# Splitting the triangular-inverse level loop of the delta rule into two head pairs on separate PSUM banks

A Trainium2 kernel in raw Bass, reviewed for correctness before it was run.

## The reference

~~~python
import jax, jax.numpy as jnp
from jax import lax
import numpy as np
D_MODEL = 1024
BATCH = 1
SEQ = 1024
DEPTH = 1
DEC_BATCH = 8
DEC_SEQ = 16
PAST_LEN = 128
CHUNK = 64
W_A = 512
CONV_A_WIDTH = 3
N_HEADS = 4
HEAD_K = 128
HEAD_V = 128
W_QK = N_HEADS * HEAD_K
W_VV = N_HEADS * HEAD_V
W_QKV = 2 * W_QK + W_VV
CONV_QKV_WIDTH = 4
D_FF = 4 * D_MODEL
IN_SIZES = (W_A, W_A, W_A, W_QKV, W_VV, N_HEADS, N_HEADS, D_MODEL, D_MODEL)
IN_WIDTH = 3 * W_A + W_QKV + W_VV + 2 * N_HEADS + 2 * D_MODEL
EPS = 1e-6
kernel_name = "hybrid_stream_gconv_gdn_step"
def _in_offsets():
    offs, acc = [], 0
    for s in IN_SIZES[:-1]:
        acc += s
        offs.append(acc)
    return offs
def rmsnorm(x, g):
    xf = x.astype(jnp.float32)
    y = xf * lax.rsqrt(jnp.mean(xf * xf, axis=-1, keepdims=True) + EPS)
    return (y * g.astype(jnp.float32)).astype(x.dtype)
def l2norm(x):
    xf = x.astype(jnp.float32)
    return xf * lax.rsqrt(jnp.sum(xf * xf, axis=-1, keepdims=True) + EPS)
def causal_conv(x, buf, w):
    width = w.shape[0]
    L = x.shape[1]
    xp = jnp.concatenate([buf.astype(x.dtype), x], axis=1)
    y = xp[:, 0:L] * w[0]
    for i in range(1, width):
        y = y + xp[:, i:i + L] * w[i]
    return y, xp[:, xp.shape[1] - (width - 1):]
def gated_delta_rule(q, k, v, beta, g, S0, chunk):
    Bn, L, H, K = q.shape
    V = v.shape[-1]
    N = L // chunk
    f32 = jnp.float32
    def blk(t):
        t = t.astype(f32).reshape((Bn, N, chunk, H) + t.shape[3:])
        return jnp.moveaxis(t, 3, 1)
    q, k, v, beta, g = blk(q), blk(k), blk(v), blk(beta), blk(g)
    gc = jnp.cumsum(g, axis=-1)
    incl = jnp.tril(jnp.ones((chunk, chunk), dtype=bool))
    strict = jnp.tril(jnp.ones((chunk, chunk), dtype=bool), k=-1)
    diff = gc[..., :, None] - gc[..., None, :]
    decay = jnp.exp(jnp.where(incl, diff, -jnp.inf))
    kk = jnp.einsum('bhnik,bhnjk->bhnij', k, k)
    A = jnp.where(strict, kk * decay * beta[..., :, None], 0.0)
    eye = jnp.eye(chunk, dtype=f32)
    rhs = jnp.concatenate([v * beta[..., None], k * (beta * jnp.exp(gc))[..., None]], axis=-1)
    sol = lax.linalg.triangular_solve(eye + A, rhs, left_side=True, lower=True,
                                      unit_diagonal=True)
    w_v, w_k = sol[..., :V], sol[..., V:]
    P = jnp.einsum('bhnik,bhnjk->bhnij', q, k) * decay
    q_g = q * jnp.exp(gc)[..., None]
    k_t = k * jnp.exp(gc[..., -1:] - gc)[..., None]
    g_last = jnp.exp(gc[..., -1])
    def step(S, inp):
        wv, wk, Pb, qg, kt, gl = inp
        U = wv - jnp.einsum('bhck,bhkv->bhcv', wk, S)
        o = jnp.einsum('bhck,bhkv->bhcv', qg, S) + jnp.einsum('bhcd,bhdv->bhcv', Pb, U)
        S = S * gl[..., None, None] + jnp.einsum('bhck,bhcv->bhkv', kt, U)
        return S, o
    xs = tuple(jnp.moveaxis(t, 2, 0) for t in (w_v, w_k, P, q_g, k_t, g_last))
    S_fin, o = lax.scan(step, S0.astype(f32), xs)
    o = jnp.transpose(o, (1, 0, 3, 2, 4)).reshape(Bn, L, H, V)
    return o, S_fin
def hybrid_layer(x, buf_a, buf_qkv, S0, chunk, norm1_g, w_in, conv_a_w, w_a_out,
                 conv_qkv_w, a_log, dt_bias, onorm_g, w_b_out, w_o, norm2_g, w_up, w_down):
    Bn, L, _ = x.shape
    xn = rmsnorm(x, norm1_g)
    proj = xn @ w_in
    b_a, c_a, x_a, qkv, z, beta_raw, a_raw, gate_a, gate_b = jnp.split(proj, _in_offsets(), axis=-1)
    u, new_buf_a = causal_conv(c_a * x_a, buf_a, conv_a_w)
    y_a = (b_a * u) @ w_a_out
    qkv_c, new_buf_qkv = causal_conv(qkv, buf_qkv, conv_qkv_w)
    qkv_c = jax.nn.silu(qkv_c)
    q, k, v = jnp.split(qkv_c, [W_QK, 2 * W_QK], axis=-1)
    q = l2norm(q.reshape(Bn, L, N_HEADS, HEAD_K)) * (HEAD_K ** -0.5)
    k = l2norm(k.reshape(Bn, L, N_HEADS, HEAD_K))
    v = v.reshape(Bn, L, N_HEADS, HEAD_V).astype(jnp.float32)
    beta = jax.nn.sigmoid(beta_raw.astype(jnp.float32))
    g = -jnp.exp(a_log.astype(jnp.float32)) * jax.nn.softplus(
        a_raw.astype(jnp.float32) + dt_bias.astype(jnp.float32))
    o, S_new = gated_delta_rule(q, k, v, beta, g, S0, chunk)
    o = rmsnorm(o, onorm_g) * jax.nn.silu(z.reshape(Bn, L, N_HEADS, HEAD_V).astype(jnp.float32))
    y_b = o.reshape(Bn, L, W_VV).astype(x.dtype) @ w_b_out
    mixed = jax.nn.sigmoid(gate_a) * y_a + jax.nn.sigmoid(gate_b) * y_b
    h = x + mixed @ w_o
    f = jnp.square(jax.nn.relu(rmsnorm(h, norm2_g) @ w_up)) @ w_down
    return h + f, new_buf_a, new_buf_qkv, S_new
def run_trunk(x, bufs_a, bufs_qkv, Ss, chunk, norm1_g, w_in, conv_a_w, w_a_out,
              conv_qkv_w, a_log, dt_bias, onorm_g, w_b_out, w_o, norm2_g, w_up, w_down,
              final_g):
    na, nq, ns = [], [], []
    for l in range(DEPTH):
        x, ba, bq, S = hybrid_layer(x, bufs_a[l], bufs_qkv[l], Ss[l], chunk, norm1_g[l], w_in[l],
                                    conv_a_w[l], w_a_out[l], conv_qkv_w[l], a_log[l], dt_bias[l],
                                    onorm_g[l], w_b_out[l], w_o[l], norm2_g[l], w_up[l], w_down[l])
        na.append(ba)
        nq.append(bq)
        ns.append(S)
    return rmsnorm(x, final_g), jnp.stack(na), jnp.stack(nq), jnp.stack(ns)
def setup_inputs(seed: int = 0) -> dict:
    key = jax.random.key(seed)
    ks = jax.random.split(key, 24)
    f32 = jnp.float32
    nrm = lambda k, s, sc: jax.random.normal(k, s, f32) * sc
    dt = jnp.exp(jax.random.uniform(ks[10], (DEPTH, N_HEADS), f32, np.log(1e-3), np.log(1e-1)))
    return {
        "x_prompt": nrm(ks[0], (BATCH, SEQ, D_MODEL), 1.0),
        "x_sample": nrm(ks[1], (DEC_BATCH, DEC_SEQ, D_MODEL), 1.0),
        "state_conv_a": nrm(ks[2], (DEPTH, DEC_BATCH, CONV_A_WIDTH - 1, W_A), 1.0),
        "state_conv_qkv": nrm(ks[3], (DEPTH, DEC_BATCH, CONV_QKV_WIDTH - 1, W_QKV), 1.0),
        "state_delta": nrm(ks[4], (DEPTH, DEC_BATCH, N_HEADS, HEAD_K, HEAD_V), HEAD_K ** -0.5),
        "norm1_g": 1.0 + nrm(ks[5], (DEPTH, D_MODEL), 0.02),
        "w_in": nrm(ks[6], (DEPTH, D_MODEL, IN_WIDTH), D_MODEL ** -0.5),
        "conv_a_w": nrm(ks[7], (DEPTH, CONV_A_WIDTH, W_A), CONV_A_WIDTH ** -0.5),
        "w_a_out": nrm(ks[8], (DEPTH, W_A, D_MODEL), W_A ** -0.5),
        "conv_qkv_w": nrm(ks[9], (DEPTH, CONV_QKV_WIDTH, W_QKV), CONV_QKV_WIDTH ** -0.5),
        "a_log": jnp.log(jax.random.uniform(ks[11], (DEPTH, N_HEADS), f32, 1.0, 16.0)),
        "dt_bias": dt + jnp.log(-jnp.expm1(-dt)),
        "onorm_g": 1.0 + nrm(ks[12], (DEPTH, HEAD_V), 0.02),
        "w_b_out": nrm(ks[13], (DEPTH, W_VV, D_MODEL), W_VV ** -0.5),
        "w_o": nrm(ks[14], (DEPTH, D_MODEL, D_MODEL), D_MODEL ** -0.5),
        "norm2_g": 1.0 + nrm(ks[15], (DEPTH, D_MODEL), 0.02),
        "w_up": nrm(ks[16], (DEPTH, D_MODEL, D_FF), D_MODEL ** -0.5),
        "w_down": nrm(ks[17], (DEPTH, D_FF, D_MODEL), D_FF ** -0.5),
        "final_g": 1.0 + nrm(ks[18], (D_MODEL,), 0.02),
    }
def reference(x_prompt, x_sample, state_conv_a, state_conv_qkv, state_delta, norm1_g, w_in,
              conv_a_w, w_a_out, conv_qkv_w, a_log, dt_bias, onorm_g, w_b_out, w_o, norm2_g,
              w_up, w_down, final_g):
    nb = x_prompt.shape[0]
    zero_a = jnp.zeros((DEPTH, nb, CONV_A_WIDTH - 1, W_A), x_prompt.dtype)
    zero_qkv = jnp.zeros((DEPTH, nb, CONV_QKV_WIDTH - 1, W_QKV), x_prompt.dtype)
    zero_S = jnp.zeros((DEPTH, nb, N_HEADS, HEAD_K, HEAD_V), jnp.float32)
    y_prompt, p_a, p_qkv, p_S = run_trunk(
        x_prompt, zero_a, zero_qkv, zero_S, CHUNK, norm1_g, w_in, conv_a_w, w_a_out,
        conv_qkv_w, a_log, dt_bias, onorm_g, w_b_out, w_o, norm2_g, w_up, w_down, final_g)
    y_sample, s_a, s_qkv, s_S = run_trunk(
        x_sample, state_conv_a, state_conv_qkv, state_delta, x_sample.shape[1], norm1_g, w_in,
        conv_a_w, w_a_out, conv_qkv_w, a_log, dt_bias, onorm_g, w_b_out, w_o, norm2_g, w_up,
        w_down, final_g)
    return (y_prompt, y_sample,
            p_a.astype(state_conv_a.dtype), p_qkv.astype(state_conv_qkv.dtype),
            p_S.astype(state_delta.dtype),
            s_a.astype(state_conv_a.dtype), s_qkv.astype(state_conv_qkv.dtype),
            s_S.astype(state_delta.dtype))
_drawn_inputs = setup_inputs
def setup_inputs(seed=0):
    import zlib
    import numpy as np
    out = dict(_drawn_inputs(seed))
    spreads = {}
    factors = {'onorm_g': 8.0, 'norm2_g': 3.423, 'final_g': 2.896}
    for name, (base, spread) in spreads.items():
        noise = np.random.default_rng([zlib.crc32(name.encode()), seed]).standard_normal(out[name].shape)
        drawn = base * np.exp(spread * noise) if base else spread * noise
        out[name] = __import__('jax').numpy.asarray(drawn.astype(out[name].dtype))
    for name, factor in factors.items():
        out[name] = (out[name] * factor).astype(out[name].dtype)
    return out
~~~

## The kernel before

This version passed the check below.

Parts that the change does not touch are left out, as marked.

~~~python
from contextlib import ExitStack
import numpy as np
import concourse.bass as bass
from concourse import mybir
ACT = mybir.ActivationFunctionType
ALU = mybir.AluOpType
F32 = mybir.dt.float32
F32R = mybir.dt.float32r
P = 128
D = 1024
KD = D // P
ROWS_P, STREAMS, SLEN = 1024, 8, 16
ROWS = ROWS_P + STREAMS * SLEN
RT = ROWS // P
NT = 3
NW = ROWS // NT
WA = 512
TA = WA // P
H = 4
WQKV = 1536
TQ = WQKV // P
COL_QKV, COL_Z, COL_BA = 3 * WA, 3 * WA + WQKV, 3 * WA + WQKV + 512
COL_GA = COL_BA + 2 * H
COL_GB = COL_GA + D
FF = 4096
FC = 512
NFC = FF // FC
EPS = 1e-6
LEVELS = 7
LEVELS_S = 4
NEG = -1.0e30
C_ID, C_ONE, C_INC, C_NEG, C_STR, C_BLK, C_LEV = 0, 128, 256, 512, 768, 1024, 1152
C_SEQ = C_LEV + LEVELS * P
C_END = C_SEQ + STREAMS
V_G1, V_G2, V_CQ, V_CA, V_ON = 0, KD, 2 * KD, 2 * KD + 4 * TQ, 2 * KD + 4 * TQ + 3 * TA
V_END = V_ON + 1
# ... lines 37 to 67 left out
def build(nc, x_prompt, x_sample, state_conv_a, state_conv_qkv, state_delta, norm1_g, w_in, conv_a_w,
# ... lines 69 to 75 left out
    with ExitStack() as stack:
        ps = stack.enter_context(nc.psum_tensor("ps", [P, 8, 512], F32))
# ... lines 78 to 115 left out
class Builder:
    def __init__(self, nc, stack, ps, at, mem, con, vec, ba, stat, half, hist_q, hist_a, xn_hi, xn_lo,
                 rows, qkv, ident, ones):
        self.nc, self.stack, self.ps, self.at, self.mem = nc, stack, ps, at, mem
# ... lines 120 to 123 left out
    def sems(self, *names):
        self.n_sems += 1
        made = [self.nc.alloc_semaphore(name=f"{n}_{self.n_sems}") for n in names]
# ... lines 127 to 143 left out
    def setup(self, table, norm1_g, norm2_g, conv_qkv_w, conv_a_w, onorm_g, state_conv_qkv,
# ... lines 145 to 150 left out
        with nc.Block() as block:
            @block.sync
            def _(sp):
                sp.dma_start(self.con[:, :], table[:, :]).then_inc(loaded, 16)
                for col, src in ((V_G1, norm1_g.rearrange("l (f p) -> (l f) p", p=P)),
                                 (V_G2, norm2_g.rearrange("l (f p) -> (l f) p", p=P)),
# ... lines 157 to 187 left out
    def norm(self, gain):
# ... lines 189 to 193 left out
        with nc.Block() as block:
# ... lines 195 to 213 left out
            def _(dve):
# ... lines 215 to 218 left out
                for r in range(RT):
                    dve.wait_ge(rooted, r + 1)
                    nc.vector.tensor_scalar(scaled[:, r, :], self.rows[:, r, :], stat[:, 2, r:r + 1], None,
                                            ALU.mult).then_inc(ready, 1)
                with dve.Fori(0, KD) as f:
# ... lines 224 to 247 left out
    def round_hi(self, raw, hi, slot, hi_done):
        self.nc.scalar.copy(hi[:, slot, :], raw[:, slot, :]).then_inc(hi_done, 1)
    def take_lo(self, raw, hi, lo, slot, lo_done):
        self.nc.vector.tensor_tensor(lo[:, slot, :], raw[:, slot, :], hi[:, slot, :].bitcast(F32),
                                     ALU.subtract).then_inc(lo_done, 1)
    def project_qkv(self, w_in):
        nc, ps = self.nc, self.ps
        L, S0 = padded(4)
        A = L - 3
# ... lines 257 to 269 left out
        STEPS = 7
# ... lines 271 to 273 left out
        with nc.Block() as block:
# ... lines 275 to 287 left out
            def _(act):
                act.wait_ge(w8_in, 16)
                nc.scalar.copy(w8_hi[:, :, :], w8[:, :, :]).then_inc(w8_split, 1)
                def split(i, s):
                    act.wait_ge(raw_ready[s], 16 * i + 16)
# ... lines 293 to 295 left out
                def evacuate(tile, s):
                    act.wait_ge(projected, tile + 1)
                    act.wait_ge(conv, STEPS * tile + 1)
                    nc.scalar.copy(pre[:, 3:3 + 2 * NW].rearrange("p (g r) -> p g r", r=NW),
                                   ps[:, 3 * s:3 * s + 2, 0:NW]).then_inc(pre_done, 1)
                    nc.scalar.copy(pre[:, 3 + 2 * NW:3 + ROWS_P], ps[:, 3 * s + 2, 0:256]).then_inc(pre_done, 1)
                    nc.scalar.copy(streams(pre)[:, :, 3:3 + SLEN],
                                   ps[:, 3 * s + 2, 256:384].rearrange("p (s t) -> p s t", t=SLEN)
                                   ).then_inc(pre_done, 1)
# ... lines 305 to 321 left out
            def _(dve):
# ... lines 323 to 330 left out
                def convolve(tile):
# ... lines 332 to 336 left out
                    dve.wait_ge(conv, STEPS * tile + 1)
                    nc.vector.tensor_scalar(acc[:, 0:A], pre[:, 0:A], tap[0], None, ALU.mult).then_inc(conv, 1)
                    for w in range(1, 4):
                        dve.wait_ge(conv, STEPS * tile + 1 + w)
                        nc.vector.scalar_tensor_tensor(acc[:, 0:A], pre[:, w:w + A], tap[w], acc[:, 0:A],
                                                       ALU.mult, ALU.add).then_inc(conv, 1)
                    tail = self.tail[:, bass.ds(tile, 1), :]
                    nc.vector.tensor_copy(tail[:, :, 0:3], pre[:, None, ROWS_P:ROWS_P + 3]).then_inc(conv, 1)
                    nc.vector.tensor_copy(tail[:, :, 3:27].rearrange("p f (s t) -> p (f s) t", t=3),
                                          streams(pre)[:, :, SLEN:SLEN + 3]).then_inc(conv, 1)
                    dve.wait_ge(tanh_done, tile + 1)
                    out = self.qkv[:, bass.ds(tile, 1), :]
                    nc.vector.scalar_tensor_tensor(out[:, :, 0:ROWS_P], th[:, None, 0:ROWS_P], 1.0,
                                                   acc[:, None, 0:ROWS_P], ALU.add, ALU.mult).then_inc(out_done, 1)
                    nc.vector.scalar_tensor_tensor(
                        out[:, :, ROWS_P:ROWS].rearrange("p f (s t) -> p (f s) t", t=SLEN),
# ... lines 353 to 367 left out
            def _(pe):
# ... lines 369 to 376 left out
                def tile(i, s):
                    pe.wait_ge(lo_done, 2 * i + s + 1)
                    if not (isinstance(i, int) and i == 0):
                        pe.wait_ge(pre_done, 6 * i + 3 * s - 3)
                    self.product(s, KD, lambda k: hi[:, s, k * P:(k + 1) * P], lambda k: lo[:, s, k * P:(k + 1) * P],
                                 self.xn_hi, self.xn_lo).then_inc(projected, 1)
                tile(0, 0)
# ... lines 384 to 412 left out
    def delta(self, a_log, dt_bias, state_delta, p_delta, s_delta):
        nc, ps, con, ba = self.nc, self.ps, self.con, self.ba
        at, t = self.at, [self.mem.t]
        def small(name, *free):
# ... lines 417 to 426 left out
        ug, dif, dec, dstr, egb = (small(n, H, P) for n in ("ug", "dif", "dec", "dstr", "egb"))
        ft, pt, qg = small("ft", H, P), small("pt", H, P), small("qg", H, P)
        kp, kt, vp = small("kp", H, P), small("kt", H, P), small("vp", H, P)
        ti, tt, yy, nwk, ww = (small(n, H, P) for n in ("ti", "tt", "yy", "nwk", "ww"))
        state = small("state", H, P)
        assert t[0] + H * STREAMS * P * 4 <= self.mem.h + RT * D * 4, (t[0] - self.mem.h)
        def over(col, chunk, cols=P):
            return v[col][:, chunk, :, None].to_broadcast([P, H, cols])
        (loaded, squared, summed, act_done, dve_done, pool_done, pe_done) = self.sems(
            "loaded", "squared", "summed", "act_done", "dve_done", "pool_done", "pe_done")
        with nc.Block() as block:
            @block.sync
            def _(sp):
                sp.dma_start(alog[:, :], a_log.to_broadcast([P, H])).then_inc(loaded, 16)
                sp.dma_start(dtb[:, :], dt_bias.to_broadcast([P, H])).then_inc(loaded, 16)
            @block.scalar
            def _(act):
# ... lines 444 to 467 left out
            def _(dve):
# ... lines 469 to 475 left out
                dve.wait_ge(loaded, 32)
                step(tt_(al["xa"], ba[:, :, H:2 * H], dtb[:, None, :].to_broadcast([P, RT, H]), ALU.add))
                step(ts_(al["sp"], al["xa"], -1.0, None, ALU.mult))
                step(tt_(al["ax"], al["xa"], al["sp"], ALU.max))
                dve.wait_ge(act_done, 3)
                step(ts_(al["den"], al["y"], 2.0, None, ALU.add))
                step(vv.reciprocal(al["rec"], al["den"]))
                step(tt_(al["sr"], al["y"], al["rec"], ALU.mult))
                step(tt_(al["s2"], al["sr"], al["sr"], ALU.mult))
                step(ts_(al["poly"], al["s2"], 1.0 / 17, None, ALU.mult))
                for k in (15, 13, 11, 9, 7, 5, 3):
                    step(stt(al["poly"], al["poly"], 1.0 / k, al["s2"], ALU.add, ALU.mult))
                step(stt(al["sp"], al["poly"], 1.0, al["sr"], ALU.add, ALU.mult))
                step(ts_(al["xa"], al["xa"], 0.0, -0.5, ALU.max, ALU.mult))
                step(tt_(al["sp"], al["xa"], al["sp"], ALU.subtract))
                step(stt(al["g"], al["sp"], 2.0, ea[:, None, :].to_broadcast([P, RT, H]), ALU.mult, ALU.mult))
                assert n[0] == 19, n
                step(tt_(gseq[:, :, :], con[:, C_SEQ:C_END, None].to_broadcast([P, STREAMS, H]),
                         v["g"][:, RT - 1, None, :].to_broadcast([P, STREAMS, H]), ALU.mult))
                dve.wait_ge(pe_done, 1)
                step(vv.tensor_copy(al["gc"], ps[:, 1, 0:RT * H].rearrange("p (r c) -> p r c", c=H)))
# ... lines 497 to 499 left out
                dve.wait_ge(summed, 2 * H)
                sums = ps[:, 0, 0:2 * H * RT].rearrange("p (h r) -> p r h", r=RT)
                step(ts_(al["k_eps"], sums[:, :, H:2 * H], 4 * EPS, None, ALU.add))
                step(ts_(al["q_eps"], sums[:, :, 0:H], 4 * EPS, P * EPS, ALU.add, ALU.mult))
                step(vv.reciprocal(al["rk2"], al["k_eps"]))
                step(tt_(al["sigma"], al["beta"], al["rk2"], ALU.mult))
                dve.wait_ge(pool_done, 1)
                step(ts_(al["vr"], al["root"], 0.5, None, ALU.mult))
            @block.tensor
            def _(pe):
                for f in range(2 * H):
                    pe.wait_ge(squared, f + 1)
                    for r in range(RT):
                        last = nc.tensor.matmul(ps[:, 0, f * RT + r:f * RT + r + 1], square[f % 2][:, r * P:(r + 1) * P],
                                                con[:, C_ONE:C_ONE + 1], start=True, stop=True)
                    last.then_inc(summed, 1)
                pe.wait_ge(dve_done, 20)
                gp = v["g"][:, 0:RT - 1, :].rearrange("p r c -> p (r c)")
                gs = v["g"][:, RT - 1, :]
                nc.tensor.matmul(ps[:, 1, 0:H * (RT - 1)], con[:, C_INC:C_INC + P], gp, start=True, stop=True)
                nc.tensor.matmul(ps[:, 1, H * (RT - 1):H * RT], con[:, C_INC + P:C_INC + 2 * P], gs, start=True, stop=True)
                nc.tensor.matmul(ps[:, 2, 0:H * (RT - 1)], self.ones, gp, start=True, stop=True)
                nc.tensor.matmul(ps[:, 2, H * (RT - 1):H * RT], con[:, C_BLK:C_BLK + P], gs, start=True, stop=True)
                nc.tensor.matmul(ps[:, 3, 0:STREAMS * H], self.ones, gseq[:, :, :].rearrange("p s c -> p (s c)"),
                                 start=True, stop=True).then_inc(pe_done, 1)
        B_KK, B_PP, B_GB, B_KR = 0, 1, 2, 3
        bank = lambda n: ps[:, n, :].rearrange("p (h c) -> p h c", c=P)
        def chunks(lo_chunk, hi_chunk, kind):
            levels = LEVELS_S if kind else LEVELS
            (staged, grown, dec_done, exp_done, strict, masked, prod1, prod2, ft_done, inputs, qg_done, t_init, lx, ly, lt,
             lc, lcd, wk_done, nwk_done, u_done, w_done, o_done, o_out, s_done, s_decayed, s_out, s_zero, stored) = self.sems(
                "staged", "grown", "dec_done", "exp_done", "strict", "masked", "prod1", "prod2", "ft_done", "inputs",
                "qg_done", "t_init", "level_x", "level_y", "level_t", "level_copied_a", "level_copied_d", "wk_done",
                "nwk_done", "u_done", "w_done", "o_done", "o_out", "s_done", "s_decayed", "s_out", "s_zero", "stored")
            tri = con[:, C_INC + kind * P:C_INC + (kind + 1) * P]
            neg = con[:, None, C_NEG + kind * P:C_NEG + (kind + 1) * P].to_broadcast([P, H, P])
            stri = con[:, None, C_STR + kind * P:C_STR + (kind + 1) * P].to_broadcast([P, H, P])
            idb = con[:, None, C_ID:C_ID + P].to_broadcast([P, H, P])
            qkv = self.qkv
            if kind:
                nwx = at("nwx", [P, STREAMS, P], F32, self.mem.t)
                wx = at("wx", [P, STREAMS, P], F32, self.mem.t + 4096)
                s_all = at("s_all", [P, H, STREAMS, P], F32, t[0])
                s_in, nwx_done, wx_done = self.sems("s_in", "nwx_done", "wx_done")
                heads = range(H)
            later = lambda i: not (isinstance(i, int) and i == 0)
            def loop(eng, body):
                body(0, lo_chunk)
                if hi_chunk - lo_chunk > 1:
                    with eng.Fori(1, hi_chunk - lo_chunk) as i:
                        body(i, i + lo_chunk)
            def part(which, n):
                return qkv[:, which * H:(which + 1) * H, bass.ds(n * P, P)]
            with nc.Block() as block:
                if kind:
# ... lines 555 to 571 left out
                def _(pool):
# ... lines 573 to 576 left out
                    def body(i, n):
# ... lines 578 to 580 left out
                        nc.gpsimd.tensor_copy(qst[:, :, :], part(0, n)).then_inc(staged, 1)
                        nc.gpsimd.tensor_copy(vst[:, :, :], part(2, n)).then_inc(staged, 1)
                        nc.gpsimd.tensor_tensor(ug[:, :, :], tri[:, None, :].to_broadcast([P, H, P]),
                                                v["g"][:, bass.ds(n, 1), :].rearrange("p r (h o) -> p (r h) o", o=1)
                                                .to_broadcast([P, H, P]), ALU.mult).then_inc(grown, 1)
                        pool.wait_ge(dec_done, 2 * i + 1)
                        nc.gpsimd.tensor_tensor(dif[:, :, :], dif[:, :, :], neg, ALU.add).then_inc(masked, 1)
                        pool.wait_ge(exp_done, 2 * i + 2)
                        nc.gpsimd.tensor_tensor(dstr[:, :, :], dec[:, :, :], stri, ALU.mult).then_inc(strict, 1)
                        nc.gpsimd.tensor_tensor(qg[:, :, :], qst[:, :, :], egb[:, :, :], ALU.mult).then_inc(qg_done, 1)
                        pool.wait_ge(ft_done, 2 * i + 1)
                        nc.gpsimd.tensor_tensor(ft[:, :, :], idb, ft[:, :, :], ALU.subtract).then_inc(ft_done, 1)
                        if not kind:
                            pool.wait_ge(o_done, i + 1)
                            pool.wait_ge(s_zero, 1)
                            nc.gpsimd.tensor_tensor(state[:, :, :], state[:, :, :],
                                                    v["egl"][:, bass.ds(n, 1), :].rearrange("p r (h o) -> p (r h) o", o=1)
                                                    .to_broadcast([P, H, P]), ALU.mult).then_inc(s_decayed, 1)
                    loop(pool, body)
                @block.scalar
                def _(act):
                    def body(i, n):
                        act.wait_ge(prod1, 3 * i + 1)
                        act.wait_ge(dec_done, 2 * i + 1)
                        nc.scalar.activation(egb[:, :, :], bank(B_GB), ACT.Exp).then_inc(exp_done, 1)
                        act.wait_ge(masked, i + 1)
                        nc.scalar.activation(dec[:, :, :], dif[:, :, :], ACT.Exp).then_inc(exp_done, 1)
                        for l in range(levels):
                            act.wait_ge(lt, levels * i + l + 1)
                            nc.scalar.copy(ti[:, :, :], bank(B_PP)).then_inc(lc, 1)
                        act.wait_ge(wk_done, i + 1)
                        nc.scalar.activation(nwk[:, :, :], bank(B_KR), ACT.Copy, scale=-1.0).then_inc(nwk_done, 1)
                        act.wait_ge(o_done, i + 1)
                        nc.scalar.copy(part(0, n), bank(B_PP)).then_inc(o_out, 1)
                    loop(act, body)
                @block.vector
                def _(dve):
                    def per_row(name, n):
                        return v[name][:, bass.ds(n, 1), :].rearrange("p r (h o) -> p (r h) o", o=1).to_broadcast([P, H, P])
                    def body(i, n):
                        tensor = nc.vector.tensor_tensor
                        dve.wait_ge(prod1, 3 * i + 1)
                        tensor(dif[:, :, :], bank(B_GB), per_row("gc", n), ALU.subtract).then_inc(dec_done, 1)
                        nc.vector.tensor_copy(ti[:, :, :], idb).then_inc(t_init, 1)
                        nc.vector.tensor_copy(tt[:, :, :], idb).then_inc(t_init, 1)
                        dve.wait_ge(prod1, 3 * i + 2)
                        tensor(kp[:, :, :], bank(B_KR), per_row("eg", n), ALU.mult).then_inc(inputs, 1)
                        tensor(kt[:, :, :], bank(B_KR), per_row("ekt", n), ALU.mult).then_inc(inputs, 1)
                        dve.wait_ge(strict, i + 1)
                        tensor(ft[:, :, :], bank(B_KK), dstr[:, :, :], ALU.mult).then_inc(prod2, 1)
                        dve.wait_ge(prod2, i + 1)
                        tensor(ft[:, :, :], ft[:, :, :], per_row("sigma", n), ALU.mult).then_inc(ft_done, 1)
                        tensor(pt[:, :, :], bank(B_PP), dec[:, :, :], ALU.mult).then_inc(dec_done, 1)
                        dve.wait_ge(prod1, 3 * i + 3)
                        tensor(vp[:, :, :], bank(B_GB), per_row("vr", n), ALU.mult).then_inc(inputs, 1)
                        for l in range(levels):
                            lev = con[:, None, C_LEV + l * P:C_LEV + (l + 1) * P].to_broadcast([P, H, P])
                            dve.wait_ge(lx, levels * i + l + 1)
                            tensor(yy[:, :, :], bank(B_KK), lev, ALU.mult).then_inc(ly, 1)
                            dve.wait_ge(lt, levels * i + l + 1)
                            nc.vector.tensor_copy(tt[:, :, :], bank(B_GB)).then_inc(lcd, 1)
                        if not kind:
                            dve.wait_ge(u_done, i + 1)
                            tensor(ww[:, :, :], bank(B_KK), per_row("sigma", n), ALU.mult).then_inc(w_done, 1)
                            dve.wait_ge(s_done, i + 1)
                            dve.wait_ge(s_decayed, i + 1)
                            tensor(state[:, :, :], bank(B_GB), state[:, :, :], ALU.add).then_inc(s_out, 1)
                        else:
                            dve.wait_ge(nwk_done, 1)
                            dve.wait_ge(s_zero, 1)
                            for h in heads:
                                if h:
                                    dve.wait_ge(u_done, h)
                                diag = nwx[:, :, :].rearrange("p s c -> p (s c)")
                                for s in range(STREAMS):
                                    ins = nc.vector.tensor_copy(nwx[:, s, s * SLEN:(s + 1) * SLEN],
                                                                nwk[:, h, s * SLEN:(s + 1) * SLEN])
                                    ins.then_inc(nwx_done, 1)
                            dve.wait_ge(u_done, H)
                            tensor(ww[:, :, :], bank(B_KK), per_row("sigma", n), ALU.mult).then_inc(w_done, 1)
                            dve.wait_ge(w_done, 1)
                            for h in heads:
                                if h:
                                    dve.wait_ge(s_done, h)
                                tensor(wx[:, :, :], ww[:, h, None, :].to_broadcast([P, STREAMS, P]),
                                       con[:, C_SEQ:C_END, None].to_broadcast([P, STREAMS, P]), ALU.mult
                                       ).then_inc(wx_done, 1)
                                dve.wait_ge(o_done, 1)
                                if h:
                                    dve.wait_ge(s_out, 2 * h)
                                tensor(s_all[:, h, :, :], s_all[:, h, :, :],
                                       egls[:, :, h:h + 1].to_broadcast([P, STREAMS, P]), ALU.mult).then_inc(s_decayed, 1)
                                dve.wait_ge(s_decayed, h + 1)
                                dve.wait_ge(s_done, h + 1)
# ... lines 675 to 677 left out
                    loop(dve, body)
                @block.tensor
                def _(pe):
                    def body(i, n):
                        mm = nc.tensor.matmul
                        if later(i):
                            pe.wait_ge(o_out, i)
                            pe.wait_ge(s_out, i)
                        pe.wait_ge(grown, i + 1)
                        mm(ps[:, B_GB, :], self.ones, ug[:, :, :].rearrange("p h c -> p (h c)"),
                           start=True, stop=True).then_inc(prod1, 1)
                        pe.wait_ge(staged, 3 * i + 3)
                        for h in range(H):
                            mm(bank(B_KK)[:, h, :], kst[:, h, :], kst[:, h, :], start=True, stop=True)
                            mm(bank(B_PP)[:, h, :], kst[:, h, :], qst[:, h, :], start=True, stop=True)
                        for h in range(H):
                            last = nc.tensor.transpose(bank(B_KR)[:, h, :], kst[:, h, :], self.ident)
                        last.then_inc(prod1, 1)
                        pe.wait_ge(exp_done, 2 * i + 1)
                        for h in range(H):
                            last = nc.tensor.transpose(bank(B_GB)[:, h, :], vst[:, h, :], self.ident)
                        last.then_inc(prod1, 1)
                        pe.wait_ge(t_init, 2 * i + 2)
                        pe.wait_ge(ft_done, 2 * i + 2)
                        pe.wait_ge(dec_done, 2 * i + 2)
                        pe.wait_ge(inputs, 3 * i + 3)
                        for l in range(levels):
                            if l:
                                pe.wait_ge(lc, levels * i + l)
                            for h in range(H):
                                last = mm(bank(B_KK)[:, h, :], ft[:, h, :], ti[:, h, :], start=True, stop=True)
                            last.then_inc(lx, 1)
                            if l:
                                pe.wait_ge(lcd, levels * i + l)
                            pe.wait_ge(ly, levels * i + l + 1)
                            for h in range(H):
                                mm(bank(B_PP)[:, h, :], tt[:, h, :], yy[:, h, :], start=True, stop=True)
                                last = mm(bank(B_GB)[:, h, :], yy[:, h, :], tt[:, h, :], start=True, stop=True)
                            last.then_inc(lt, 1)
                        pe.wait_ge(lcd, levels * i + levels)
                        for h in range(H):
                            last = mm(bank(B_KR)[:, h, :], kp[:, h, :], tt[:, h, :], start=True, stop=True)
                        last.then_inc(wk_done, 1)
                        pe.wait_ge(lc, levels * i + levels)
                        if not kind:
                            pe.wait_ge(s_zero, 1)
                            pe.wait_ge(nwk_done, i + 1)
                            for h in range(H):
                                mm(bank(B_KK)[:, h, :], tt[:, h, :], vp[:, h, :], start=True, stop=False)
                                last = mm(bank(B_KK)[:, h, :], nwk[:, h, :], state[:, h, :], start=False, stop=True)
                            last.then_inc(u_done, 1)
                            pe.wait_ge(w_done, i + 1)
                            pe.wait_ge(qg_done, i + 1)
                            for h in range(H):
                                mm(bank(B_PP)[:, h, :], state[:, h, :], qg[:, h, :], start=True, stop=False)
                                last = mm(bank(B_PP)[:, h, :], ww[:, h, :], pt[:, h, :], start=False, stop=True)
                            last.then_inc(o_done, 1)
                            for h in range(H):
                                last = mm(bank(B_GB)[:, h, :], kt[:, h, :], ww[:, h, :], start=True, stop=True)
                            last.then_inc(s_done, 1)
                        else:
                            for h in heads:
                                mm(bank(B_KK)[:, h, :], tt[:, h, :], vp[:, h, :], start=True, stop=False)
                                pe.wait_ge(s_in, 16 * H)
                                pe.wait_ge(nwx_done, STREAMS * (h + 1))
                                for s in range(STREAMS):
                                    last = mm(bank(B_KK)[:, h, :], nwx[:, s, :], s_all[:, h, s, :],
                                              start=False, stop=(s == STREAMS - 1))
                                last.then_inc(u_done, 1)
                            pe.wait_ge(w_done, 1)
                            pe.wait_ge(qg_done, 1)
                            for h in heads:
                                for s in range(STREAMS):
                                    mm(bank(B_PP)[:, h, s * SLEN:(s + 1) * SLEN], s_all[:, h, s, :],
                                       qg[:, h, s * SLEN:(s + 1) * SLEN], start=(s == 0), stop=False)
                                last = mm(bank(B_PP)[:, h, :], ww[:, h, :], pt[:, h, :], start=False, stop=True)
                            last.then_inc(o_done, 1)
                            for h in heads:
# ... lines 756 to 758 left out
                                for x in range(2):
                                    last = mm(ps[:, 4 + x, :], kt[:, h, :],
                                              wx[:, 4 * x:4 * x + 4, :].rearrange("p s v -> p (s v)"),
                                              start=True, stop=True)
                                last.then_inc(s_done, 1)
                    loop(pe, body)
# ... lines 765 to 771 left out
        with nc.Block() as block:
# ... lines 773 to 785 left out
            def _(dve):
# ... lines 787 to 790 left out
                for r in range(RT + 1):
                    if r < RT:
                        if r >= 2:
                            dve.wait_ge(spread, r - 1)
                        nc.vector.tensor_tensor(diag[r % 2][:, :, :], self.ident[:, None, :].to_broadcast([P, H, P]),
                                                v["f"][:, r, :, None].to_broadcast([P, H, P]),
                                                ALU.mult).then_inc(diag_done, 1)
                    if r:
# ... lines 799 to 803 left out
            def _(pe):
                for h in range(H):
                    pe.wait_ge(o_sq, h + 1)
                    for r in range(RT):
                        last = nc.tensor.matmul(ps[:, 0, h * RT + r:h * RT + r + 1], square[h % 2][:, r * P:(r + 1) * P],
                                                con[:, C_ONE:C_ONE + 1], start=True, stop=True)
                    last.then_inc(o_sum, 1)
                for r in range(RT):
# ... lines 812 to 814 left out
                    nc.tensor.matmul(ps[:, 1 + r % 2, :], self.ones, diag[r % 2][:, :, :].rearrange("p h c -> p (h c)"),
                                     start=True, stop=True).then_inc(spread, 1)
    def gate_o(self, w_in):
        nc, ps = self.nc, self.ps
# ... lines 819 to 827 left out
        cols = w_in[0].rearrange("(k p) c -> p k c", p=P)
        wide = lambda a: a.rearrange("p (g r) -> p g r", r=NW)
        with nc.Block() as block:
            @block.sync
# ... lines 832 to 874 left out
            def _(pe):
                for u in range(H):
                    pe.wait_ge(lo_done, u + 1)
                    if u >= 2:
                        pe.wait_ge(silu, u - 1)
                    self.product(u % 2, KD, lambda k: hi[:, u % 2, k * P:(k + 1) * P],
                                 lambda k: lo[:, u % 2, k * P:(k + 1) * P], self.xn_hi, self.xn_lo
                                 ).then_inc(projected, 1)
    def merge(self, branch, w_in, w_out):
# ... lines 884 to 900 left out
        outs = w_out[0].rearrange("(k p) c -> p k c", p=P)
        wide = lambda a: a.rearrange("p (g r) -> p g r", r=NW)
        N = KD // 2
        later = lambda i: not (isinstance(i, int) and i == 0)
        with nc.Block() as block:
            @block.sync
# ... lines 907 to 975 left out
            def _(pe):
                def pair(i):
                    for s in range(2):
                        pe.wait_ge(lo_done[s], i + 1)
                        if later(i) or s:
                            pe.wait_ge(tanh_done, 2 * i + s)
                        self.product(1, KD, lambda k: hi[:, s, k * P:(k + 1) * P],
                                     lambda k: lo[:, s, k * P:(k + 1) * P], self.xn_hi, self.xn_lo
                                     ).then_inc(gate_done, 1)
                        pe.wait_ge(lo_done[2], i + 1)
                        if later(i) or s:
                            pe.wait_ge(merged, 2 * i + s)
                        self.product(0, 4, lambda k: hi[:, 2, (2 * k + s) * P:(2 * k + s + 1) * P],
                                     lambda k: lo[:, 2, (2 * k + s) * P:(2 * k + s + 1) * P], self.y_hi, self.y_lo
                                     ).then_inc(y_done, 1)
                pair(0)
                with pe.Fori(1, N) as i:
                    pair(i)
    def branch_a(self, w_in):
        nc, ps = self.nc, self.ps
        L, S0 = padded(3)
        A = L - 2
# ... lines 998 to 1010 left out
        U = 3 * TA
        COLS = (WA, 2 * WA, 0)
        STEPS = 6
# ... lines 1014 to 1024 left out
        with nc.Block() as block:
# ... lines 1026 to 1034 left out
            def _(act):
                for u in range(U + 1):
# ... lines 1037 to 1041 left out
                    if u % 3 == 1:
                        f = u // 3
                        act.wait_ge(projected, u)
                        if f:
                            act.wait_ge(u_in, 3 * f)
                        nc.scalar.copy(c_sb[:, :].rearrange("p (g r) -> p g r", r=NW), self.three((u - 1) % 2)
                                       ).then_inc(c_out, 1)
                    if u and u % 3 == 0:
                        f = u // 3 - 1
                        act.wait_ge(out, 3 * f + 3)
                        nc.scalar.copy(self.y_hi[:, f, :], gated[:, :]).then_inc(y_hi_done, 1)
            @block.vector
            def _(dve):
                nc.vector.memset(pre[:, 0:2], 0.0).then_inc(cleared, 1)
                dve.wait_ge(cleared, 1)
                for u in range(U + 1):
# ... lines 1058 to 1061 left out
                    if u and u % 3 == 2:
# ... lines 1063 to 1070 left out
                        tap = [self.vec[:, V_CA + w * TA + f:V_CA + w * TA + f + 1] for w in range(3)]
                        nc.vector.tensor_scalar(acc[:, 0:A], pre[:, 0:A], tap[0], None, ALU.mult).then_inc(conv, 1)
                        for w in range(1, 3):
                            dve.wait_ge(conv, STEPS * f + 1 + w)
# ... lines 1075 to 1098 left out
    def residual(self, w_o, x_prompt, x_sample):
# ... lines 1100 to 1102 left out
        XB = 3
# ... lines 1104 to 1176 left out
    def mlp(self, w_up, w_down):
# ... lines 1178 to 1191 left out
        with nc.Block() as block:
# ... lines 1193 to 1212 left out
            def _(act):
# ... lines 1214 to 1226 left out
                def round_act(c, j):
                    act.wait_ge(squared, 4 * c + (j + 1))
                    nc.scalar.copy(a_hi[:, j, :], act_t[:, :]).then_inc(a_hi_done, 1)
                def chunk(c, last):
                    for j in range(4):
# ... lines 1232 to 1272 left out
            def _(pe):
# ... lines 1274 to 1282 left out
                def chunk(c):
                    for j in range(4):
# ... lines 1285 to 1289 left out
                        self.product(j % 2, KD, lambda k: hi[:, j, k * P:(k + 1) * P],
                                     lambda k: lo[:, j, k * P:(k + 1) * P], self.xn_hi, self.xn_lo).then_inc(up_done, 1)
                    for half in range(2):
                        pe.wait_ge(lo_done, 8 * c + (6 + 2 * half))
# ... lines 1294 to 1310 left out
    def final(self, final_g, y_prompt, y_sample):
# ... lines 1312 to 1316 left out
        with nc.Block() as block:
            @block.sync
            def _(sp):
                sp.dma_start(gain[:, :], final_g[None, :].to_broadcast([P, D])).then_inc(loaded, 16)
                for r in range(RT):
                    sp.wait_ge(done, r + 1)
# ... lines 1323 to 1350 left out
_INS = ["x_prompt", "x_sample", "state_conv_a", "state_conv_qkv", "state_delta", "norm1_g", "w_in", "conv_a_w",
        "w_a_out", "conv_qkv_w", "a_log", "dt_bias", "onorm_g", "w_b_out", "w_o", "norm2_g", "w_up", "w_down",
        "final_g"]
_OUTS = [(1, ROWS_P, D), (STREAMS, SLEN, D), (1, 1, 2, WA), (1, 1, 3, WQKV), (1, 1, H, P, P),
         (1, STREAMS, 2, WA), (1, STREAMS, 3, WQKV), (1, STREAMS, H, P, P)]
def kernel(**inputs):
# ... lines 1357 to 1365 left out
    for name, a in arrays.items():
        args.append(nc.dram_tensor(name, a.shape, _mybir.dt.from_np(a.dtype), kind="ExternalInput").ap())
    for i, shape in enumerate(_OUTS):
        args.append(nc.dram_tensor(f"out_{i}", shape, _mybir.dt.float32, kind="ExternalOutput").ap())
# ... lines 1370 to 1373 left out
~~~

## The change

The level loop that builds the inverse of the unit-triangular matrix runs four heads as one group, so TensorE, VectorE and ScalarE mostly wait for each other. The change splits the heads into two pairs, gives each pair its own three PSUM banks (0 to 2 and 4 to 6), and signals each pair separately, so that one pair's products run while the other is evacuated. The last level no longer computes or copies `ti`, because only `tt` is used after the loop.

~~~diff
--- before.py
+++ after.py
@@ -523,8 +523,10 @@
                 nc.tensor.matmul(ps[:, 3, 0:STREAMS * H], self.ones, gseq[:, :, :].rearrange("p s c -> p (s c)"),
                                  start=True, stop=True).then_inc(pe_done, 1)
         B_KK, B_PP, B_GB, B_KR = 0, 1, 2, 3
         bank = lambda n: ps[:, n, :].rearrange("p (h c) -> p h c", c=P)
+        pair_bank = lambda n, g: ps[:, 4 * g + n, 0:2 * P].rearrange("p (h c) -> p h c", c=P)
+        pair = lambda a, g: a[:, 2 * g:2 * g + 2, :]
         def chunks(lo_chunk, hi_chunk, kind):
             levels = LEVELS_S if kind else LEVELS
             (staged, grown, dec_done, exp_done, strict, masked, prod1, prod2, ft_done, inputs, qg_done, t_init, lx, ly, lt,
              lc, lcd, wk_done, nwk_done, u_done, w_done, o_done, o_out, s_done, s_decayed, s_out, s_zero, stored) = self.sems(
@@ -604,11 +606,12 @@
                         act.wait_ge(dec_done, 2 * i + 1)
                         nc.scalar.activation(egb[:, :, :], bank(B_GB), ACT.Exp).then_inc(exp_done, 1)
                         act.wait_ge(masked, i + 1)
                         nc.scalar.activation(dec[:, :, :], dif[:, :, :], ACT.Exp).then_inc(exp_done, 1)
-                        for l in range(levels):
-                            act.wait_ge(lt, levels * i + l + 1)
-                            nc.scalar.copy(ti[:, :, :], bank(B_PP)).then_inc(lc, 1)
+                        for l in range(levels - 1):
+                            for g in range(2):
+                                act.wait_ge(lt, 2 * levels * i + (2 * l + g + 1))
+                                nc.scalar.copy(pair(ti, g), pair_bank(B_PP, g)).then_inc(lc, 1)
                         act.wait_ge(wk_done, i + 1)
                         nc.scalar.activation(nwk[:, :, :], bank(B_KR), ACT.Copy, scale=-1.0).then_inc(nwk_done, 1)
                         act.wait_ge(o_done, i + 1)
                         nc.scalar.copy(part(0, n), bank(B_PP)).then_inc(o_out, 1)
@@ -633,13 +636,15 @@
                         tensor(pt[:, :, :], bank(B_PP), dec[:, :, :], ALU.mult).then_inc(dec_done, 1)
                         dve.wait_ge(prod1, 3 * i + 3)
                         tensor(vp[:, :, :], bank(B_GB), per_row("vr", n), ALU.mult).then_inc(inputs, 1)
                         for l in range(levels):
-                            lev = con[:, None, C_LEV + l * P:C_LEV + (l + 1) * P].to_broadcast([P, H, P])
-                            dve.wait_ge(lx, levels * i + l + 1)
-                            tensor(yy[:, :, :], bank(B_KK), lev, ALU.mult).then_inc(ly, 1)
-                            dve.wait_ge(lt, levels * i + l + 1)
-                            nc.vector.tensor_copy(tt[:, :, :], bank(B_GB)).then_inc(lcd, 1)
+                            lev = con[:, None, C_LEV + l * P:C_LEV + (l + 1) * P].to_broadcast([P, 2, P])
+                            for g in range(2):
+                                dve.wait_ge(lx, 2 * levels * i + (2 * l + g + 1))
+                                tensor(pair(yy, g), pair_bank(B_KK, g), lev, ALU.mult).then_inc(ly, 1)
+                            for g in range(2):
+                                dve.wait_ge(lt, 2 * levels * i + (2 * l + g + 1))
+                                nc.vector.tensor_copy(pair(tt, g), pair_bank(B_GB, g)).then_inc(lcd, 1)
                         if not kind:
                             dve.wait_ge(u_done, i + 1)
                             tensor(ww[:, :, :], bank(B_KK), per_row("sigma", n), ALU.mult).then_inc(w_done, 1)
                             dve.wait_ge(s_done, i + 1)
@@ -701,25 +706,30 @@
                         pe.wait_ge(ft_done, 2 * i + 2)
                         pe.wait_ge(dec_done, 2 * i + 2)
                         pe.wait_ge(inputs, 3 * i + 3)
                         for l in range(levels):
-                            if l:
-                                pe.wait_ge(lc, levels * i + l)
-                            for h in range(H):
-                                last = mm(bank(B_KK)[:, h, :], ft[:, h, :], ti[:, h, :], start=True, stop=True)
-                            last.then_inc(lx, 1)
-                            if l:
-                                pe.wait_ge(lcd, levels * i + l)
-                            pe.wait_ge(ly, levels * i + l + 1)
-                            for h in range(H):
-                                mm(bank(B_PP)[:, h, :], tt[:, h, :], yy[:, h, :], start=True, stop=True)
-                                last = mm(bank(B_GB)[:, h, :], yy[:, h, :], tt[:, h, :], start=True, stop=True)
-                            last.then_inc(lt, 1)
-                        pe.wait_ge(lcd, levels * i + levels)
+                            for g in range(2):
+                                if l:
+                                    pe.wait_ge(lc, 2 * (levels - 1) * i + (2 * l + g - 1))
+                                for x in range(2):
+                                    last = mm(pair_bank(B_KK, g)[:, x, :], ft[:, 2 * g + x, :], ti[:, 2 * g + x, :],
+                                              start=True, stop=True)
+                                last.then_inc(lx, 1)
+                            for g in range(2):
+                                if l:
+                                    pe.wait_ge(lcd, 2 * levels * i + (2 * l + g - 1))
+                                pe.wait_ge(ly, 2 * levels * i + (2 * l + g + 1))
+                                for x in range(2):
+                                    h = 2 * g + x
+                                    if l < levels - 1:
+                                        mm(pair_bank(B_PP, g)[:, x, :], tt[:, h, :], yy[:, h, :], start=True, stop=True)
+                                    last = mm(pair_bank(B_GB, g)[:, x, :], yy[:, h, :], tt[:, h, :],
+                                              start=True, stop=True)
+                                last.then_inc(lt, 1)
+                        pe.wait_ge(lcd, 2 * levels * i + 2 * levels)
                         for h in range(H):
                             last = mm(bank(B_KR)[:, h, :], kp[:, h, :], tt[:, h, :], start=True, stop=True)
                         last.then_inc(wk_done, 1)
-                        pe.wait_ge(lc, levels * i + levels)
                         if not kind:
                             pe.wait_ge(s_zero, 1)
                             pe.wait_ge(nwk_done, i + 1)
                             for h in range(H):
~~~

## The check

The check is the build for the chip, then a run in the instruction-level simulator with its race detector on. The run must end, and the outputs must be finite and agree with the reference within bounds. The ways it can end:

A. it passes
B. a data race: two accesses to the same memory (SBUF, PSUM or DRAM) that nothing orders, a PSUM bank conflict among them
C. a semaphore race: a wait that different increments can meet, or an increment or clear that is not ordered with a wait and can change what the wait sees
D. deadlock or hang: instructions wait on each other for ever, whether the build finds the cycle, the simulator stops, or the run times out
E. NaN or inf turns up in an output or on the way
F. wrong values: finite, but they differ from the reference by more than the check allows
G. a read of memory that was never written or still holds another tile's data, or an access out of bounds
H. the build refuses the kernel: no space, an operand or instruction that the hardware rules do not allow, or a check of the builder such as low-precision accumulation
I. the chip stops the program with an error

## The review, before the run

**Semaphore counts.** Each chunk now has `2*levels` increments of `lx`, `ly`, `lt` and `lcd`, and `2*(levels-1)` of `lc`. The order is always g0, g1 within a level.
- The (l, g) increment is number `2l+g+1`, which is what VectorE waits for on `lx` and `lt`, ScalarE on `lt`, and TensorE on `ly`.
- The previous level's pair is number `2(l-1)+g+1 = 2l+g-1`, which is the value in TensorE's `lc` and `lcd` waits.
- Chunk strides agree: 14 for `lx`, `ly`, `lt`, `lcd` and 12 for `lc` at seven levels; 8 and 6 at four levels, where there is only i = 0.
- ScalarE skips the last two `lt` values of a chunk and resumes at `2*levels*(i+1)+1`, which is correct.
- Each semaphore has one incrementing engine.

**Removed wait on `lc`.** This place deserves the least trust. At l = levels-1, g = 1, TensorE waits for `lc` at `2(levels-1)`, which is every copy of the chunk. The later writes of bank 1 (`state` by `qg`) therefore follow all reads by ScalarE. The next chunk's `tensor_copy(ti, idb)` is ordered by ScalarE → `lc` → TensorE → `prod1` → VectorE. After the loop only `tt` is read, so dropping the last product into `B_PP` loses nothing.

**PSUM reuse inside the loop.**
- KK (banks 0, 4): VectorE reads it and increments `ly`. TensorE has waited for that `ly` before rewriting the bank at the next level.
- PP (banks 1, 5): ScalarE reads it. The `lc` wait at the head of the next level covers it.
- GB (banks 2, 6): VectorE reads it. The `lcd` wait precedes the next write.
- With these waits, no bank is shared by two engines at once. The PSUM page of the Trainium skill asks for ordering by bank and quadrant, and these waits give it.

**PSUM at the edges.**
- Entry: banks 0, 1 and 2 were read for `ft`, `pt` and `vp`, covered by `ft_done`, `dec_done` and `inputs`.
- Exit: `pe.wait_ge(lcd, 2 * levels * i + 2 * levels)` covers banks 2 and 6. The final `ly` waits cover 0 and 4.
- In the sample chunk, `ps[:, 4 + x, :]` reuses banks 4 and 5 only after those waits.

**SBUF reuse.**
- `yy`: rewritten after `lx` of the next level, which follows TensorE's reads; VectorE has also waited for `lt`.
- `tt` and `ti`: rewritten only after `lt` of the same pair, which TensorE issues after reading both.
- Pair slices `2*g:2*g+2` are disjoint, so g0 can be written while g1 is read.

**Deadlock.** TensorE's order is KK g0, KK g1, then PP/GB g0, g1. VectorE's order is `yy` g0, g1, then `tt` g0, g1. Every wait refers to an increment earlier in that chain; no cycle exists.

**Written bits and unwritten data.** All products in the loop use `start=True, stop=True`, so a cleared bit elsewhere in the bank does no harm. Readers of pair banks touch only columns 0:256, and both 128-column slices are written first. Later full-bank reads of 0, 1 and 2 follow full four-head writes. The accumulating `u` and `o` groups are unchanged.

**Shapes.** `pair_bank` is [P, 2, 128], `lev` is broadcast to [P, 2, P], and the largest bank index is 6 of 8. The lambdas are called at once, so no late binding arises.

**Numerics.** Same operands per head, same level masks, same order of levels.

**Residual risk.** The omitted sync and Pool lines could wait on a level semaphore with the old counts, although nothing shown suggests it. More distinct register-valued waits per `Fori` body could strain the build.

Chances: A 91%, B 3%, C 1%, D 1%, E 0.5%, F 1.5%, G 0.5%, H 1%, I 0.5%.

Forecast: A

## The result

The version passed the check.

## Which parts matter

Each of these was run through the same check:

- the change without its part at lines 608 to 610 (from `for l in range(levels):`) of the kernel before: failed with a data race ("RaceCondition: Single-core race (core 0) / WRITE(ti_74_1378) without proper synchronization with prior op READ(ti_74_1378) which is PE instruction #1288, but this WRITE is only synchronized with PE instructions through #1287. / Prior Instruction I-2008 :  PE Matmult wait:S[level_copied_a_7]>=1 out=[dt.float32@ps_set:[[4096, 128], [1, 128]]] in=[dt.float32@ti_74_1378_set:[[512, 128], [1, 128]], dt.float32@ft_68_1372_set:[[512, 128], [1, 128]]] start_tensor_calc=True stop_tensor_calc=True tile_size=(128, 128) tile_position=(0, 0) ")
- the change without its part at lines 637 to 641 (from `lev = con[:, None, C_LEV + l * P:C_LEV + (l + 1) * P].to_broadcast([P,`) of the kernel before: deadlocked ("DeadlockException: Deadlock detected! / simulate(): machine quiescent with 45 timeline(s) still parked — deadlock: /   core 0 I-1592: parked on SemWait { wait: SyncWait { sync_type: semaphore, id: 161, ant_name: Some("s_out_7"), wait_mode: sem_ge_imm, wait_value: Some(8), wait_reg: None }, receive_overhead_ns: 0 }")
- the change without its part at lines 705 to 717 (from `if l:`) of the kernel before: read memory that it had not written, or went out of bounds ("RuntimeError: Attempt to read data for sbuf tensor yy_76_1380 (id: 81) accessed memory that's potentially conflicting with /   - rows_10_58 (line 75, ")

## Why

The change passes because every engine counts half-levels the same way, and each pair's buffers are handed over by that pair's own increment. The three runs with a part left out show that all three engines must change together.

**ScalarE and `lc`.** For (l, g), ScalarE waits for `lt` at `2l+g+1` and copies only `pair(ti, g)`. TensorE's next-level wait, `2 * (levels - 1) * i + (2 * l + g - 1)`, names exactly that copy.
- With the old ScalarE loop, each copy writes all of `ti`. The second copy is released by the second `lt`.
- By then TensorE may pass `lc >= 1` and read `ti` for pair 0. That wait is l = 1, g = 0, i = 0, since 2·1+0−1 = 1.
- The tool reported this: `WRITE(ti_74_1378) without proper synchronization with prior op READ(ti_74_1378)`, with the reader waiting on `S[level_copied_a_7]>=1`. The write was ordered only through #1287. In code order, the instruction before that reader is the last product of level 0, pair 1, which raises `lt` to 2.

**VectorE and `ly`.** TensorE needs `2*levels` increments of `ly` per chunk. The old VectorE loop gives `levels`.
- The half-levels still interlock for a while. TensorE then stops in the first chunk at `ly >= levels + 1`, which is 8 at seven levels (l = 3, g = 1).
- VectorE meanwhile leaves its loop. In code order, TensorE's `ly` wait comes before its `wk_done` and `u_done` increments, and VectorE's next wait needs one of them: `u_done`, or `nwk_done` in the sample chunk.
- TensorE therefore waits for an increment VectorE will not give, and VectorE waits for one TensorE has not reached. The printed parking on `s_out_7` at 8 is downstream of this.

**TensorE and `yy`.** VectorE fills `yy` pair 0, then pair 1. The new TensorE waits for `ly` separately before each pair.
- The old TensorE waits only for `ly >= 1` at level 0 and then multiplies all four heads.
- Heads 2 and 3 of `yy` are not yet written: VectorE is still waiting for `lx >= 2`, which the old loop has not given.
- The result was a read of `yy_76_1380` in memory still belonging to `rows_10_58`. That the read was at head 2 comes from counting the code; the message names no head.

**PSUM banks.** Pair 0 uses banks 0 to 2 and pair 1 banks 4 to 6.
- Before rewriting at level l+1, TensorE has waited for `ly` (KK), `lc` (PP) and `lcd` (GB) of the same pair at level l.
- ScalarE reading PP and VectorE reading GB of one pair are in different banks. The PSUM page of the Trainium skill treats bank and quadrant as the unit to guard.

**The shorter `ti` chain.** The last level makes no `B_PP` product, so `lc` grows by `2*(levels-1)` per chunk. Its last wait, at l = levels−1, g = 1, equals the chunk total: 12 for the prompt, 6 for the sample chunk. All of ScalarE's level-loop reads of banks 1 and 5 are therefore finished before the later products into `B_PP`, or into `ps[:, 4 + x, :]`, and `pe.wait_ge(lc, levels * i + levels)` is redundant. A stride of `2 * levels` on `lc` would ask from the second chunk on for increments that never come (not run).

**Not settled.** Deleting the old `lc` wait was not tested by itself. Keeping it looks harmless, since 7(i+1) never exceeds 12(i+1) (not run). No printed figure shows that the split is faster.

## On a chip

The PSUM page of the Trainium skill says the hardware neither arbitrates nor stalls two engines on one bank and quadrant but raises a collision error; the waits in the code keep the engines apart, yet no chip run is shown here to confirm it. Whether the pairs really overlap in time is shown by nothing here.

## The review in hindsight

The forecast was right. The deciding step was writing each wait as the number of its increment: "The (l, g) increment is number `2l+g+1`", "The previous level's pair is number `2(l-1)+g+1 = 2l+g-1`", with separate chunk strides for `lc` and the others. The three runs fail where one engine keeps the old numbering or the old four-head width, so they confirm that this was the point to check. The argument for the removed `lc` wait is also sound, though no run isolates it.

There is a small gap. Under "PSUM at the edges" the review says the sample chunk reuses banks 4 and 5 "only after those waits", having just listed `lcd` and `ly`. Bank 5 is pair 1's `B_PP` and is read by ScalarE, so neither of those counts that read. The last `lc` wait does, at 2·3+1−1 = 6, equal to the sample chunk's six copies. The review had that fact under the removed wait but did not connect it here. The conclusion is unaffected.

## What to carry to other kernels

When a loop shared by several engines is cut into smaller handoffs, number every increment and check each engine's waits, strides and slice widths against the same numbering. The runs show that one engine left on the old scheme can give a race, a deadlock or a read of unwritten memory, depending on which engine it is. When a step is dropped from the last trip, give that semaphore its own stride and check that whatever uses the buffer again is ordered after a wait for its full count.
